# A change to a kernel

A Trainium2 kernel in Tile. Each change is traced through the code before it is run; then its result is given, and at the end why.

## The inputs

From the reference program:

~~~python
D_MODEL = 1024
BATCH = 1
SEQ = 256
DEPTH = 1
GRID_W = 64
CTX_LEN = 256
EPS = 1e-6
GLA_HEADS = 4
GLA_DK = 64
GLA_DV = 128
GLA_RANK = 16
GLA_TAU = 16.0
GLA_CHUNK = 64
GLA_QK_W = GLA_HEADS * GLA_DK
GLA_V_W = GLA_HEADS * GLA_DV
MLA_HEADS = 8
MLA_Q_RANK = 256
MLA_KV_RANK = 128
MLA_NOPE = 64
MLA_ROPE = 32
MLA_V = 64
MLA_QK = MLA_NOPE + MLA_ROPE
MLA_SCALE = MLA_QK ** -0.5
ROPE_BASE = 10000.0
Q_BLOCK = 128
N_EXPERTS = 32
TOP_K = 4
D_FF = 1024
SWIGLU_LIMIT = 7.0
SWIGLU_ALPHA = 1.702
IN_SPLITS = (GLA_QK_W, GLA_QK_W, GLA_V_W, GLA_V_W, GLA_RANK, GLA_RANK,
             MLA_Q_RANK, MLA_KV_RANK, MLA_ROPE, D_MODEL, D_MODEL)
D_IN = sum(IN_SPLITS)
kernel_name = "hybrid_gla_mla_moe_diffusion_block"
~~~

The reference program's inputs, by name, type and shape:

~~~text
x: float32 [1, 256, 1024]
c: float32 [1, 1024]
ctx: float32 [1, 256, 1024]
c_ctx: float32 [1024]
w_mod: float32 [1, 1024, 6144]
b_mod: float32 [1, 6144]
g_pre_mix: float32 [1, 1024]
g_post_mix: float32 [1, 1024]
g_pre_ffn: float32 [1, 1024]
g_post_ffn: float32 [1, 1024]
w_in: float32 [1, 1024, 4032]
gla_w_a2_f: float32 [1, 16, 256]
gla_b_a_f: float32 [1, 256]
gla_w_a2_b: float32 [1, 16, 256]
gla_b_a_b: float32 [1, 256]
gla_g_norm: float32 [1, 128]
mla_g_q: float32 [1, 256]
mla_w_uq: float32 [1, 256, 768]
mla_g_kv: float32 [1, 128]
mla_w_uk: float32 [1, 128, 512]
mla_w_uv: float32 [1, 128, 512]
w_br_gla: float32 [1, 512, 1024]
w_br_mla: float32 [1, 512, 1024]
w_out: float32 [1, 1024, 1024]
router_w: float32 [1, 1024, 32]
router_b: float32 [1, 32]
w_gate: float32 [1, 32, 1024, 1024]
b_gate: float32 [1, 32, 1024]
w_up: float32 [1, 32, 1024, 1024]
b_up: float32 [1, 32, 1024]
w_down: float32 [1, 32, 1024, 1024]
b_down: float32 [1, 32, 1024]
~~~

## The kernel

This version passes the check below. Parts that the changes do not touch are left out, as marked.

~~~python
from contextlib import ExitStack
import concourse.bass as bass
import concourse.tile as tile
from concourse import mybir
from concourse.bass import ds, ts
from concourse._compat import with_exitstack
F32 = mybir.dt.float32
F32R = mybir.dt.float32r
BF16 = mybir.dt.bfloat16
I32 = mybir.dt.int32
U32 = mybir.dt.uint32
AF = mybir.ActivationFunctionType
ALU = mybir.AluOpType
PSUM = bass.MemoryType.PSUM
D = 1024
EPS = 1e-6
NE = 32
SLOTS = 64
MORE = 32
EB = 2
# ... lines 21 to 30 left out
def _cols(table):
    at, n = {}, 0
    for name, w in table:
        at[name] = (n, w)
# ... lines 35 to 40 left out
class Ring:
    def __init__(self, nc, sources, follow=None):
        self.nc, self.sources, self.follow = nc, sources, follow
        self.pools, self.slots = [], 0
        self.loaded, self.issued, self.taken, self.freed = {}, 0, 0, 0
        self.order, self.last = [], None
    def add(self, pool, tag, bufs, times=1):
        self.order += [(pool, tag, bufs)] * times
        self.slots = len(self.order)
    def pump(self, most=None):
        last = min(len(self.sources), self.freed + self.slots, self.issued + (most or len(self.sources)))
        while self.issued < last:
            i = self.issued
            pool, tag, bufs = self.order[i % self.slots]
            shape, src = self.sources[i]
# ... lines 56 to 64 left out
    def take(self):
        v = self.loaded.pop(self.taken)
        self.taken += 1
        return v
# ... lines 69 to 71 left out
class Slots:
    def __init__(self, nc, pool, plan):
        self.nc, self.pool, self.plan = nc, pool, list(plan)
        self.views, self.slot, self.last = {}, {}, {}
        self.busy = set()
    def pump(self, most=None):
        left = []
        waiting = set(self.busy)
        for name, tag, shape, src in self.plan:
            if tag in waiting or most == 0:
                waiting.add(tag)
# ... lines 83 to 86 left out
            waiting.add(tag)
# ... lines 88 to 94 left out
    def take(self, name):
        return self.views.pop(name)
# ... lines 97 to 100 left out
def block_kernel(ctx: ExitStack, tc: tile.TileContext, a, out):
# ... lines 102 to 107 left out
    const = ctx.enter_context(tc.tile_pool(name="const", bufs=1))
    ring_z = ctx.enter_context(tc.tile_pool(name="ring_z", bufs=1))
    ring_a = ctx.enter_context(tc.tile_pool(name="ring_a", bufs=1))
# ... lines 111 to 138 left out
    ring = Slots(nc, ring_a, [(n, "wa" + t, *loads[n]) for n, t in plan])
    def follow(ins, prev):
        if prev is not None:
            tc.add_manual_dep(ins.ins, prev.ins.name,
                              mybir.DependencyInfo(mybir.DependencyClass.NoSync, mybir.DependencyReason.DATA),
                              reason="in the order of use")
    src = []
    for e in range(NE):
        for n in ("w_gate", "w_up", "w_down"):
            for c in range(2):
# ... lines 149 to 151 left out
                elif e == NE - 1 and n == "w_up":
                    shape, w = rows_of(a[n][e], c)
# ... lines 154 to 157 left out
    def ahead(pool, tag, dma):
        moe.add(pool, tag, 1)
        moe.last = dma
# ... lines 161 to 166 left out
    def mm(o, l, r, start, stop):
        nc.tensor.matmul(o, l, r, start=start, stop=stop)
# ... lines 169 to 177 left out
    def zbank(name, shape=(128, 512)):
        return psz.tile(list(shape), F32, tag="z", bufs=4, name=name)
    def bank(name, shape=(128, 512)):
        return ps.tile(list(shape), F32, tag="b", bufs=3, name=name)
    def mbank(name, shape=(128, 512)):
        return ps.tile(list(shape), F32, tag="m", bufs=1, name=name)
    ws_cm, wsp = pool("ws")
    pre_cm, pre = pool("pre")
    def C(name):
        if name in CST:
            o, w = CST[name]
            return cst[:, o:o + w]
        o, w = TAB[name]
        return tab[:, o:o + w]
    def ptile(name, shape, dt=F32):
        return pre.tile(shape, dt, tag=name, name=name)
# ... lines 194 to 212 left out
    hs = [[p.tile([128, 8, 256], F32R, tag=f"h{i}" + t, name=f"h{i}" + t) for t in "hl"] for i, p in enumerate((hxp, pre))]
# ... lines 214 to 247 left out
    one = const.tile([128, 32], F32, name="one")
    nc.vector.memset(one, 1.0)
    sums = ring_z.tile([128, 4096], F32, tag="wz0", name="sums")
    low = sums[:, 2048:].rearrange("p (i s n) -> p i s n", i=2, s=2)
    sums = dict(f=sums[:, :2048], g=sums[:, 2048:])
    def mod_part(name, jj, done=True):
        c, acc, first = int(name[1]), sums[name[0]], name[1] == "0" and jj == 0
# ... lines 255 to 257 left out
        for n in range(2):
            v, to = w[:, ts(n, 1024)], acc[:, ts(n, 1024)]
# ... lines 260 to 272 left out
        for jj in range(4):
            nc.tensor.transpose(pt[:, jj], ms[:, ts(jj, 128)], C("ident"))
# ... lines 275 to 286 left out
    def split(src, p, tag, bufs=2, w=1024, eng=None):
        shape = list(src.shape)
# ... lines 289 to 291 left out
        hi, lo = (p.tile([128, w], F32R, tag=tag + t, bufs=bufs, name=tag + t)[:, :n] for t in "hl")
        if len(shape) == 3:
            hi = hi.rearrange("p (a b) -> p a b", a=shape[1])
            lo = lo.rearrange("p (a b) -> p a b", a=shape[1])
# ... lines 296 to 300 left out
        for _ in range(n):
# ... lines 302 to 325 left out
        for half in range(2):
# ... lines 327 to 337 left out
    def modulated(k):
# ... lines 339 to 345 left out
        for i in range(2):
            hi, lo = (v[:, k] for v in hs[i])
            nc.vector.tensor_sub(lo, t[:, i], hi.bitcast(F32))
    for s in range(4):
# ... lines 350 to 352 left out
        for g in range(2):
            p = bank(f"pht{s}{g}", (128, 4, 128))
            for k in range(4):
                nc.tensor.transpose(p[:, k], xt[s][:, ts(4 * g + k, 128)], C("ident"))
            to = xnT(s // 2, 4 * g, 4)[:, :, ts(s % 2, 128)]
# ... lines 358 to 360 left out
    def weights(k):
        if k % 2 == 0:
            parts[k // 2] = [wsp.tile([128, 2, 512], F32R, tag="ws" + t, bufs=2, name="ws" + t) for t in "hl"]
        hi, lo = (t[:, k % 2] for t in parts[k // 2])
        nc.scalar.copy(hi, w0[:, k])
        yield
        nc.vector.tensor_sub(lo, w0[:, k], hi.bitcast(F32))
        yield
# ... lines 369 to 427 left out
    for _ in z:
# ... lines 429 to 479 left out
    def cols_steps(w, c, outs, eng=None):
        hi, lo = split(w[:, :, ts(c, 128)], wsp, "ws", eng=eng)
# ... lines 482 to 487 left out
        for _ in cols_steps(w, c, outs):
            pass
    def tok_steps(w, c0, n, outs, j0, step, per_bank=1):
        hi, lo = split(w[:, j0:j0 + step, c0:c0 + n], wsp, "ws")
        yield
        for jj in range(step):
# ... lines 494 to 501 left out
    def work():
# ... lines 503 to 515 left out
        w2 = ring.take("p2")
# ... lines 517 to 606 left out
            nc.tensor.transpose(p[:, k], pe[:, ts(k, 128)], C("ident"))
# ... lines 608 to 629 left out
                nc.tensor.transpose(p[:, k, ts(s, 128)], zk[:, s, ts(k, 128)], C("ident"))
# ... lines 631 to 653 left out
        nc.scalar.activation(pe, p, AF.Exp, bias=mx[:, 0:1], accum_out=mx[:, 1:2])
# ... lines 655 to 681 left out
        for d, jj in ((0, 0), (1, 1)):
# ... lines 683 to 698 left out
    sel = const.tile([128, 32], BF16, name="selb")
# ... lines 700 to 702 left out
    bias = sums["f"].rearrange("p (a b) -> p a b", a=2)
# ... lines 704 to 722 left out
        for _ in range(n):
# ... lines 724 to 728 left out
        for _ in range(pool):
# ... lines 730 to 761 left out
    def decays(t):
        p = bank(f"p_cum{t}", (128, 2, 2, 128))
        for d in range(2):
            for pr in range(2):
                mm(p[:, d, pr], la[:, t, 256 * d + 128 * pr:256 * d + 128 * pr + 128],
                   C("cumb" if d else "cumf"), True, True)
# ... lines 768 to 770 left out
        nc.scalar.activation(e2, p, AF.Exp, scale=-1.0)
        p = bank(f"p_rev{t}", (128, 2, 256))
        for d in range(2):
            mm(p[:, d], C("revb" if d else "revf"), la[:, t, 256 * d:256 * d + 256], True, True)
# ... lines 775 to 778 left out
        for c in range(2):
            r = slice(64 * c, 64 * c + 64)
            nc.vector.tensor_mul(kx[t][c][r], er[r], zk[r, t:t + 1].to_broadcast([64, 2, 256]))
        return e1, e2
    ee = [decays(0)]
    Q(1, "g1:0")
    ee.append(decays(1))
# ... lines 786 to 788 left out
    Q(1, "g1:1")
    def states(i):
        ps_ = []
        for d in range(2):
# ... lines 793 to 795 left out
            ps_.append((p, c))
        for d, (p, c) in enumerate(ps_):
            last = 64 * (c % 2) + (63 if d == 0 else 0)
            for pr in range(2):
                nc.vector.scalar_tensor_tensor(st[:, c + 1 - 2 * d, d, pr], st[:, c, d, pr],
                                               ee[c // 2][0][:, d, pr, last:last + 1], p[:, d, pr],
                                               op0=ALU.mult, op1=ALU.add)
    def queries(t):
        for d in range(2):
            for i in range(2):
                r = slice(64 * i, 64 * i + 64)
# ... lines 807 to 817 left out
    pos, ats, ons, ros = {}, {}, {}, {}
    def scores(t, d):
        if d == 0:
            pos[t] = bank(f"po{t}", (128, 4, 128))
        for pr in range(2):
            p = bank(f"p_at{t}{d}{pr}", (128, 2, 128))
            mm(p, ee[t][1][:, d, pr], qx[d][:, pr].rearrange("p a b -> p (a b)"), True, True)
            at = ats[pr] = gla.tile([128, 2, 128], F32, tag="at", bufs=2, name=f"at{t}{d}{pr}")
            m = C("cumb" if d else "cumf")
            nc.vector.scalar_tensor_tensor(at, p, 16.0, m.unsqueeze(1).to_broadcast([128, 2, 128]),
                                           op0=ALU.mult, op1=ALU.mult)
    def inner(t, d):
        for pr in range(2):
            for i in range(2):
                hd = 2 * pr + i
                mm(pos[t][:, hd], ats[pr][:, i], gv[:, t, ts(hd, 128)], d == 0 and hd == 0, False)
    def outer(t):
        po = pos[t]
# ... lines 836 to 842 left out
    def norm(t):
# ... lines 844 to 846 left out
        for hd in range(4):
            nc.scalar.activation(ons[t][:, hd], pos[t][:, hd], AF.Square, accum_out=so[:, hd:hd + 1])
        rstd(ros[t], so, 128)
    def normed_o(t):
        nc.vector.tensor_mul(ons[t], pos[t], ros[t].unsqueeze(2).to_broadcast([128, 4, 128]))
    def outputs(t):
        p = bank(f"p_og{t}", (128, 4, 128))
        for hd in range(4):
            nc.tensor.transpose(p[:, hd], ons[t][:, hd], C("ident"))
        o32 = gla.tile([128, 4, 128], F32, tag="er", bufs=2, name=f"o32{t}")
        def store():
            nc.vector.scalar_tensor_tensor(o32, p, P("gnorm"), sg[:, :, ts(t, 128)], op0=ALU.mult, op1=ALU.mult)
            nc.scalar.copy(og[0][:, :, ts(t, 128)], o32)
            nc.vector.tensor_sub(og[1][:, :, ts(t, 128)], o32, og[0][:, :, ts(t, 128)].bitcast(F32))
        later.append(store)
# ... lines 862 to 869 left out
    Q(1, "g2:0")
    norm(0)
    scores(1, 0)
    Q(1, "g2:1")
# ... lines 874 to 887 left out
    nc.vector.tensor_scalar(ltb, C("revbc"), 16.0, None, op0=ALU.mult)
    nc.vector.memset(oneb, 1.0)
    nc.vector.tensor_copy(sel, C("sel"))
    Q(1, pool=2)
    ring.done("g2")
    fA, fB = mods
    p = zbank("p_rc")[:, :32]
    for j in range(8):
        mm(p, fB[:, 0, j:j + 1].to_broadcast([128, 128]), rw[:, j], j == 0, j == 7)
    Q(1, pool=2)
    nc.vector.tensor_add(rb, rb, p)
    nc.vector.tensor_mul(rw, rw, fA[:, 0].unsqueeze(2).to_broadcast([128, 8, 32]))
# ... lines 900 to 906 left out
    ahead(ring_b, "wb0", None)
# ... lines 908 to 910 left out
    for _ in pool_steps:
        pass
    ahead(ring_b, "wb1", None)
    ring.done("g3")
# ... lines 915 to 920 left out
    def row_all(dst, k, mk):
        for n in range(2):
            p = mk("p_row")
            g = 32 * (2 * k + n)
            mm(p, C("ident")[:, g:g + 1].to_broadcast([128, 128]), rows, True, True)
            nc.scalar.copy(dst[:, ts(n, 512)], p)
    late = ctx.enter_context(tc.tile_pool(name="late", bufs=1, side="right", reuse_waits="tile"))
    op_cm, opl = pool("outp", side="right", reuse_waits="tile")
    bd = late.tile([128, D], F32, name="bd")
    nc.sync.dma_start(bd[:32], a["b_down"])
    x1 = late.tile([128, 2, D], F32, name="x1")
    for t in range(2):
        nc.sync.dma_start(x1[:, t], a["x"][ts(t, 128)])
    gta = opl.tile([128, D], F32, name="gta")
    meh = opl.tile([128, 8, 256], F32R, name="meh")
    mel = opl.tile([128, 8, 256], F32R, name="mel")
    for b, o, name in ((1, om, "w_br_mla"), (0, og, "w_br_gla")):
        w = w_br.pop(name, None) or ring.take(name)
        for c in range(4):
            hi, lo = w_br.pop(4 * (1 - b) + c, None) or split(w[:, :, ts(c, 256)], wsp, "ws")
            p = zbank(f"p_br{c}{b}", (128, 2, 256))
            for i in range(2):
                for k in range(4):
                    mm3(p[:, i], (hi[:, k, ts(i, 128)], lo[:, k, ts(i, 128)]),
# ... lines 945 to 947 left out
            with tc.issue_after(last_e.ins):
                nc.scalar.activation(v, v, AF.Sigmoid)
            nc.vector.tensor_mul(v, v, p)
            if b == 0:
                nc.vector.tensor_add(v, v, zm[1][:, 2 * c:2 * c + 2])
                nc.scalar.copy(meh[:, 2 * c:2 * c + 2], v)
                nc.vector.tensor_sub(mel[:, 2 * c:2 * c + 2], v, meh[:, 2 * c:2 * c + 2].bitcast(F32))
        ring.done(name)
        if b:
            ahead(ring_b, "wb2", None)
            ahead(ring_z, "wz0", None)
    row_all(gta, 0, mbank)
    comb = late.tile([128, 2, 32], F32, name="comb")
    maskb = late.tile([128, 2, 32], BF16, name="maskb")
    posm = late.tile([128, 2, 32], F32, name="posm")
    mx = late.tile([128, 2, 8], F32, name="mx")
    ix = late.tile([128, 2, 8], U32, name="ix")
    ixf = late.tile([128, 2, 4], F32, name="ixf")
    iota = C("iota")
    sx = late.tile([128, 8], F32, name="sx")
    rx = late.tile([128, 8], F32, name="rx")
    r2 = [late.tile([128, 1], F32, name=f"r2_{t}") for t in range(2)]
    zero = late.tile([128, 1], BF16, name="zero")
    nc.vector.memset(zero, 0.0)
    eq = [late.tile([128, 32, 4], F32, name=f"eq{t}") for t in range(2)]
    sm = [late.tile([128, 8], F32, name=f"sm{t}") for t in range(2)]
    def softmax(t, step):
        v = sm[t]
        if step == 0:
            nc.vector.tensor_scalar(v[:, 4:5], mx[:, t, 0:1], -1.0, None, op0=ALU.mult)
            nc.scalar.activation(v[:, 0:4], mx[:, t, 0:4], AF.Exp, bias=v[:, 4:5], accum_out=v[:, 5:6])
        else:
            nc.vector.reciprocal(v[:, 6:7], v[:, 5:6])
            nc.vector.tensor_scalar(v[:, 0:4], v[:, 0:4], v[:, 6:7], None, op0=ALU.mult)
            nc.vector.tensor_mul(eq[t], eq[t], v[:, 0:4].unsqueeze(1).to_broadcast([128, 32, 4]))
            nc.vector.tensor_reduce(comb[:, t], eq[t], axis=mybir.AxisListType.X, op=ALU.add)
    wo = [ring.take("wo0"), ring.take("wo1")]
    pos = [[zbank(f"p_out{t}{n}") for n in range(2)] for t in range(2)]
# ... lines 986 to 988 left out
    def part(k):
        if k not in parts:
            src = wo[k // 4][:, k % 4]
            if k in (4, 5):
                hi, lo = (pre.tile([128, 1024], F32R, tag=("om", "og")[k - 4] + n, name=f"wo{k}{n}") for n in "hl")
                nc.scalar.copy(hi, src)
                nc.vector.tensor_sub(lo, src, hi.bitcast(F32))
                parts[k] = hi, lo
            else:
                parts[k] = split(src, wsp, "ws")
        return parts[k]
    def out_mm(k, t, n):
        hi, lo = part(k)
        mm3(pos[t][n], (meh[:, k, ts(t, 128)], mel[:, k, ts(t, 128)]), (hi[:, ts(n, 512)], lo[:, ts(n, 512)]),
            k == 0, k == 7)
    def rstd2(dst, h):
        nc.vector.tensor_scalar(dst, h[:, 0:1], h[:, 1:2], EPS, op0=ALU.add, op1=ALU.add)
        nc.gpsimd.tensor_tensor(dst, dst, C("nhalf")[:, :1], op=ALU.pow)
    vs, hTs = {}, {}
    def normed(t, n):
        if n == 0:
            vs[t] = opl.tile([128, D], F32, tag="v", bufs=2, name=f"v{t}")
        v = vs[t]
        nc.scalar.activation(v[:, ts(n, 512)], pos[t][n], AF.Square, scale=D ** -0.5, accum_out=sx[:, 2 * t + n:2 * t + n + 1])
        if n == 1:
            rstd2(rx[:, t:t + 1], sx[:, 2 * t:2 * t + 2])
        nc.vector.tensor_mul(v[:, ts(n, 512)], pos[t][n], gta[:, ts(n, 512)])
    def residual(t):
        v = vs[t]
        for n in range(2):
            nc.vector.scalar_tensor_tensor(x1[:, t, ts(n, 512)], v[:, ts(n, 512)], rx[:, t:t + 1], x1[:, t, ts(n, 512)],
                                           op0=ALU.mult, op1=ALU.add)
    def turned(t):
        hT = hTs[t] = opl.tile([128, 8, 128], F32, tag="hT", bufs=2, name=f"h2T{t}")
        ps_ = [bank(f"p_h2T{t}{g}", (128, 4, 128)) for g in range(2)]
        for g in range(2):
            for k in range(4):
                nc.tensor.transpose(ps_[g][:, k], x1[:, t, ts(4 * g + k, 128)], C("ident"))
        nc.scalar.copy(hT[:, :4], ps_[0])
        (nc.vector.tensor_copy if t else nc.scalar.copy)(hT[:, 4:], ps_[1])
    def square(t, g):
        nc.scalar.activation(vs[t][:, ts(g, 512)], x1[:, t, ts(g, 512)], AF.Square, scale=D ** -0.5,
# ... lines 1031 to 1036 left out
    lgs = [late.tile([128, 32], F32, name=f"lg{t}") for t in range(2)]
    def best(t, p):
        lg = lgs[t]
        nc.vector.scalar_tensor_tensor(lg, p, r2[t], rb, op0=ALU.mult, op1=ALU.add)
        nc.vector.max(mx[:, t], lg)
        nc.vector.max_index(ix[:, t], mx[:, t], lg)
        nc.vector.tensor_scalar(ixf[:, t], ix[:, t, :4], 1.0, None, op0=ALU.add)
    def choose(t):
        nc.vector.tensor_tensor(eq[t], iota[:, :32].unsqueeze(2).to_broadcast([128, 32, 4]),
                                ixf[:, t].unsqueeze(1).to_broadcast([128, 32, 4]), op=ALU.is_equal)
        with nc.allow_low_precision(reason="0 or 1"):
            nc.vector.tensor_reduce(maskb[:, t], eq[t], axis=mybir.AxisListType.X, op=ALU.add)
# ... lines 1049 to 1051 left out
    def warm(n):
        for _ in range(n):
            mm(pw, zero.to_broadcast([128, 128]), zero.to_broadcast([128, 512]), True, True)
# ... lines 1055 to 1057 left out
                out_mm(k, t, n)
    for n in range(2):
        for k in range(4, 8):
            out_mm(k, 0, n)
        normed(0, n)
    residual(0)
    for k in range(4, 8):
        out_mm(k, 1, 0)
    normed(1, 0)
    turned(0)
    square(0, 0)
    for k in range(4, 8):
        out_mm(k, 1, 1)
    normed(1, 1)
    square(0, 1)
    rstd2(r2[0], sx[:, 4:6])
    p0 = logits(0)
    warm(5)
    residual(1)
    best(0, p0)
    square(1, 0)
    turned(1)
    square(1, 1)
    rstd2(r2[1], sx[:, 6:8])
    p1 = logits(1)
    choose(0)
    softmax(0, 0)
    best(1, p1)
    choose(1)
    softmax(1, 0)
    close(psz_cm)
    pa_cm, psa = pool("ps_acc", space=PSUM, reuse_waits="tile")
    acc = [[psa.tile([128, 512], F32, tag=f"acc{t}{n}", name=f"acc{t}{n}") for n in range(2)] for t in range(2)]
    for t in range(2):
        for n in range(2):
            mm(acc[t][n], zero.to_broadcast([128, 128]), zero.to_broadcast([128, 512]), True, False)
    warm(4)
    p = bank("p_pos", (128, 3, 32))
    mm(p[:, 0], ltb, maskb[:, 0], True, True)
    mm(p[:, 1], ltb, maskb[:, 1], True, False)
    mm(p[:, 1], oneb, maskb[:, 0], False, True)
    mm(p[:, 2], oneb, maskb[:, 0], True, False)
# ... lines 1100 to 1106 stand in the diff
    def bankb(name, shape=(128, 512), tag="b"):
        return psb.tile(list(shape), F32, tag=tag, bufs=2, name=name)
    close(op_cm)
    close(pre_cm)
    close(ws_cm)
    rings = {"a": ring_a}
    for n in "cde":
        rings[n] = ctx.enter_context(tc.tile_pool(name="ring_" + n, bufs=1, reuse_waits="tile"))
    mo = ctx.enter_context(tc.tile_pool(name="moe", bufs=1, side="right", reuse_waits="tile"))
    for t in RING_E.split():
        moe.add(rings[t[0]], "w" + t, 1)
# ... lines 1118 to 1145 stand in the diff
        nc.vector.tensor_copy(xg[1], p[:, 256:])
        yield
        for n in range(2):
            p = bankb(f"p_xT{n}", (128, 2, 128))
            for b in range(2):
                nc.tensor.transpose(p[:, b], xg[n][:, ts(b, 128)], C("ident"))
            for b in range(2):
                for h in range(2):
                    j = 4 * h + 2 * n + b
                    to, src = X[:, j, ds(SLOTS * i, SLOTS)], p[:, b, ts(h, SLOTS)]
                    if b:
                        nc.scalar.activation(to, src, AF.Identity, bias=fB[:, 0, j:j + 1], scale=fA[:, 0, j:j + 1])
# ... lines 1158 to 1197 stand in the diff
        p = bankb("p_xT", (128, 2, rep, MORE))
        for b in range(2):
            nc.tensor.transpose(p[:, b], xg[:, ts(b, 128)], C("ident"))
        X = mo.tile([128, 8, MORE], F32, tag="X" + tag, name="X")
        Xv = X.rearrange("p (q b) s -> p b q s", b=2)
# ... lines 1203 to 1262 stand in the diff
        nt = slots // 16
        p = bankb("p_aT", (128, nt, 128), tag="b" if tag else "g")
        for k in range(nt):
            nc.tensor.transpose(p[:, k], u[:, ts(k, 128)], C("ident"))
# ... lines 1267 to 1295 stand in the diff
    first = gather_one(X, G, 0)
    next(first)
    tf = late.tile([1, 32, 6], F32, name="tf")
# ... lines 1299 to 1376 stand in the diff
            nc.vector.tensor_copy(cbT[:32], p[:32])
            for t in range(2):
                for n in range(2):
# ... lines 1380 to 1407 stand in the diff
    def finish(t, n):
        o, x, r = v[t][:, ts(n, 512)], x1[:, t, ts(n, 512)], rx[:, 4 * t:4 * t + 1]
        if t or n:
            nc.vector.scalar_tensor_tensor(o, o, r, x, op0=ALU.mult, op1=ALU.add)
        else:
            nc.gpsimd.tensor_add(o, o, x)
        nc.sync.dma_start(out[ts(t, 128), ts(n, 512)], o)
    def scaled(t, n):
        nc.vector.tensor_mul(v[t][:, ts(n, 512)], acc[t][n], gtf[:, ts(n, 512)])
    for n in range(2):
        for t in range(2):
            q, r = sx[:, 4 * t:4 * t + 2], rx[:, 4 * t:4 * t + 1]
            jx = mo.tile([128, 512], F32, tag="s" if n else "g", name=f"jf{t}{n}")
            nc.scalar.activation(jx, acc[t][n], AF.Square, accum_out=q[:, n:n + 1])
            if n:
                nc.vector.tensor_add(r, q[:, 0:1], q[:, 1:2])
                rstd(r, r, D)
            if not (n and t):
                scaled(t, n)
    nc.scalar.activation(v[0][:, :512], v[0][:, :512], AF.Identity, scale=rx[:, 0:1])
    finish(0, 1)
    scaled(1, 1)
    finish(0, 0)
    for n in range(2):
        finish(1, n)
    tc_out.__exit__(None, None, None)
    close(pb_cm)
    close(pa_cm)
def _constants():
    import numpy as np
    f = np.float32
    n = 128
    u, t = np.arange(n)[:, None], np.arange(n)[None, :]
    same = (u // 64) == (t // 64)
    c = {}
    c["ident"] = np.eye(n)
    c["cumf"] = (same & (u <= t)) / 16.0
    c["cumb"] = (same & (u >= t)) / 16.0
    c["revf"] = (same & (u > t)) / 16.0
    c["revb"] = (same & (u < t)) / 16.0
    c["revfc"] = (u > t) / 16.0
    c["revbc"] = (u < t) / 16.0
    c["ones"] = np.full((n, n), 1 / 16.0)
    c["iota"] = np.broadcast_to(np.arange(1, 97), (n, 96))
    sel = np.zeros((n, 32))
    for k in range(96):
        sel[k, k % 32] = 1
    c["sel"] = sel
    c["sel2"] = np.stack([np.arange(n) % 32 == k for k in range(2)], axis=1)
    c["nhalf"] = np.full((n, 8), -0.5)
    c["bounds"] = np.broadcast_to(np.arange(SLOTS, 256, MORE) + 0.5, (n, 6))
# ... lines 1459 to 1461 left out
    for ch in range(32):
        pos = (tok // 64 if ch < 16 else tok % 64).astype(f)
        ang[ch] = pos * inv[ch % 8]
# ... lines 1465 to 1487 left out
    return [np.concatenate([np.asarray(c[k], f).reshape(n, -1) for k, _ in t], axis=1) for t in (_CST, _TAB)]
SWAP = [ch + 8 if ch % 16 < 8 else ch - 8 for ch in range(32)]
def _layout(i):
# ... lines 1491 to 1498 left out
    d["cc"] = np.stack([g["c"][0].reshape(128, 8), g["c_ctx"].reshape(128, 8)], axis=-1)
# ... lines 1500 to 1502 left out
    d["pc"] = np.concatenate([col(v) for v in (g["g_pre_mix"][0], m[0], m[1], g["g_pre_ffn"][0], m[3], m[4],
                                               g["mla_g_q"][0], g["mla_g_kv"][0], g["gla_g_norm"][0])], axis=1)
# ... lines 1505 to 1509 left out
    p0 = np.concatenate([w[:, 1536:1568], zero, kr, kr, w[:, 1824:1952], w[:, 1568:1824]], axis=1)
# ... lines 1511 to 1521 left out
    q = np.concatenate([nope, rope, sw], axis=-1)
    q[:, 1::2] = np.concatenate([rope, sw, nope], axis=-1)[:, 1::2]
    d["w_uq"] = q.reshape(2, 128, 4, 256).transpose(2, 1, 0, 3)
    d["w_uk"], d["w_uv"] = g["mla_w_uk"][0], g["mla_w_uv"][0]
    for n in ("w_br_gla", "w_br_mla", "w_out", "w_gate", "w_up", "w_down", "b_down"):
# ... lines 1527 to 1531 left out
def kernel(**inputs):
# ... lines 1533 to 1536 left out
    a = {n: nc.dram_tensor(f"in_{n}_dram", v.shape, mybir.dt.from_np(v.dtype), kind="ExternalInput").ap()
# ... lines 1538 to 1543 left out
~~~

## The check

Each version is built for the chip and then run in the instruction-level simulator with its race detector on. The run must end, and the outputs must be finite and agree with the reference within bounds. A version can fail by a data race, a semaphore race, a deadlock, NaN or inf, wrong values, a read of memory that it has not written, or a refusal by the build. The simulator fills memory that was never written with NaN and refuses most reads of bytes that still belong to an earlier tile. Tile gives a tile its slot at its first write; tiles of one tag take their slots in the order in which the code first writes them, while other ready work may be reordered; a deadlock over slots is found when the kernel is built. The race detector takes semaphore waits and drains, with what follows from them, as order. Queue order serves between TensorE's matmuls and transposes, except in the row-tile case below; on another engine it does not order a compute instruction's write after an earlier compute instruction's read, whatever the distance. It also counts as data races, when nothing orders them, two engines on one PSUM bank and 32-partition quadrant, reads included; two matmuls from different row tiles of one tiling mode into one bank and quadrant; and two Pool instructions in which different Q7 cores both read or both write the same 16 partitions, the cores being counted from each operand's start partition. A wait on an engine's compute instruction covers its earlier compute instructions. Most reads of SBUF or PSUM bytes last written under another tensor's name are refused, padding included.

## Change 1, to the kernel above

~~~diff
--- before.py
+++ after.py
@@ -1100,7 +1100,7 @@
     mm(p[:, 2], oneb, maskb[:, 1], False, True)
     nc.vector.scalar_tensor_tensor(posm, p[:, 0:2], 1.0, maskb, op0=ALU.add, op1=ALU.mult)
     count = late.tile([1, 32], F32, name="count")
-    trips = late.tile([1, 32], I32, name="trips")
+    trips = late.tile([1, 40], I32, name="trips")
     nc.scalar.copy(count, p[0:1, 2])
     close(ps_cm)
     pb_cm, psb = pool("ps_moe", space=PSUM, side="right", reuse_waits="tile")
@@ -1118,28 +1118,28 @@
     ring = moe
     ring.pump()
     loaded = ring.last
+    def slot_ids(at, slots):
+        return iota[:, at:at + slots].unsqueeze(1).to_broadcast([128, 128 // slots, slots])
     def select(G, i, e):
         for t in range(2):
-            nc.vector.tensor_scalar(G[:, t, i], iota[:, :SLOTS], posm[:, t, e:e + 1], r2[t], op0=ALU.is_equal, op1=ALU.mult)
-    def gather(X, G, i, ne):
-        c = slice(SLOTS * i, SLOTS * (i + ne))
-        for g in range(2):
-            p = bankb("p_xg", (128, 4, SLOTS * ne))
-            for k in range(4):
-                for t in range(2):
-                    mm(p[:, k], x1[:, t, ts(4 * g + k, 128)], G[:, t, i:i + ne].rearrange("p a b -> p (a b)"), t == 0, t == 1)
-            for k in range(4):
-                j = 4 * g + k
-                if k % 2:
-                    nc.scalar.activation(X[:, j, c], p[:, k], AF.Identity, bias=fB[:, 0, j:j + 1], scale=fA[:, 0, j:j + 1])
-                else:
-                    nc.vector.tensor_scalar(X[:, j, c], p[:, k], fA[:, 0, j:j + 1], fB[:, 0, j:j + 1],
-                                            op0=ALU.mult, op1=ALU.add)
+            nc.vector.tensor_scalar(G[:, t, i], slot_ids(0, SLOTS), posm[:, t, e:e + 1], r2[t], op0=ALU.is_equal, op1=ALU.mult)
+    def gather(X, G, g):
+        p = bankb("p_xg", (128, 4, SLOTS * EB))
+        for k in range(4):
+            for t in range(2):
+                mm(p[:, k], x1[:, t, ts(4 * g + k, 128)], G[:, t, :, 0], t == 0, t == 1)
+        for k in range(4):
+            j = 4 * g + k
+            if k % 2:
+                nc.scalar.activation(X[:, j], p[:, k], AF.Identity, bias=fB[:, 0, j:j + 1], scale=fA[:, 0, j:j + 1])
+            else:
+                nc.vector.tensor_scalar(X[:, j], p[:, k], fA[:, 0, j:j + 1], fB[:, 0, j:j + 1],
+                                        op0=ALU.mult, op1=ALU.add)
     def gather_one(X, G, i):
         p = bankb("p_xg")
         for t in range(2):
             for q in range(2):
-                mm(p[SLOTS * q:SLOTS * q + SLOTS], G[:, t, i], x1[:, t, ts(q, 512)], t == 0, t == 1)
+                mm(p[SLOTS * q:SLOTS * q + SLOTS], G[:, t, i, 0], x1[:, t, ts(q, 512)], t == 0, t == 1)
         yield
         xg = [mo.tile([128, 512], F32, tag=n, name="xg")[:, :256] for n in "su"]
         nc.scalar.copy(xg[0], p[:, :256])
@@ -1158,40 +1158,37 @@
                     else:
                         nc.vector.tensor_scalar(to, src, fA[:, 0, j:j + 1], fB[:, 0, j:j + 1], op0=ALU.mult, op1=ALU.add)
         yield
-    def weights(es):
-        n = SLOTS + MORE
-        W = mo.tile([128, 2, EB, n], F32, tag="W", name="W")
-        for t in range(2):
-            for i, e in enumerate(es):
-                nc.vector.tensor_scalar(W[:, t, i], iota, posm[:, t, e:e + 1], comb[:, t, e:e + 1],
-                                        op0=ALU.is_equal, op1=ALU.mult)
-        p = bankb("p_sw", (128, EB, 2, 128))
+    def flat2(v):
+        return v.rearrange("p a b -> p (a b)")
+    def slot_weights(G, es):
+        p = bankb("p_wt", (128, EB))
+        for i, e in enumerate(es):
+            for t in range(2):
+                mm(p[:, i:i + 1], flat2(G[:, t, i]), combr[:, t, e:e + 1], t == 0, t == 1)
+        wt = mo.tile([128, EB], F32, tag="wt", bufs=2, name="wt")
+        nc.vector.tensor_copy(wt, p)
+        return wt
+    def slot_tokens(G):
+        p = bankb("p_st", (128, EB, 2, 128))
         for i in range(EB):
             for t in range(2):
-                nc.tensor.transpose(p[:n, i, t], W[:, t, i], C("ident"))
-        S = mo.tile([128, EB, 2, 128], F32, tag="S", bufs=2, name="S")
-        nc.scalar.copy(S[:n], p[:n])
+                mm(p[:, i, t], flat2(G[:, t, i]), C("ident"), True, True)
+        S = mo.tile([128, EB, 2, 128], F32R, tag="S", bufs=2, name="S")
+        nc.vector.tensor_scalar(S, p, 0.0, None, op0=ALU.is_gt)
         return S
     def block_tiles():
-        return (mo.tile([128, 2, EB, SLOTS], F32, tag="G", name="G"),
+        return (mo.tile([128, 2, EB, 128 // SLOTS, SLOTS], F32, tag="G", name="G"),
                 mo.tile([128, 8, EB * SLOTS], F32, tag="X", bufs=2, name="X"))
-    def prepare(es):
-        G, X = block_tiles()
-        for i, e in enumerate(es):
-            select(G, i, e)
-        gather(X, G, 0, EB)
-        return X, weights(es)
-    def more_gather(e, at, tag="1", pos=None):
+    def more_gather(at, posm, tag="1"):
         rep = 128 // MORE
-        G = mo.tile([128, 2, MORE], F32, tag="G" + tag, name="G")
+        G = mo.tile([128, 2, rep, MORE], F32, tag="G" + tag, name="G")
         for t in range(2):
-            at_ = posm[:, t, e:e + 1] if pos is None else pos[:, t]
-            nc.vector.tensor_scalar(G[:, t], iota[:, at:at + MORE], at_, r2[t], op0=ALU.is_equal, op1=ALU.mult)
+            nc.vector.tensor_scalar(G[:, t], slot_ids(at, MORE), posm[:, t], r2[t], op0=ALU.is_equal, op1=ALU.mult)
         yield None
         p = bankb("p_xg", (128, D // rep))
         for t in range(2):
             for q in range(rep):
-                mm(p[MORE * q:MORE * q + MORE], G[:, t], x1[:, t, ts(q, D // rep)], t == 0, t == 1)
+                mm(p[MORE * q:MORE * q + MORE], G[:, t, 0], x1[:, t, ts(q, D // rep)], t == 0, t == 1)
         xg = mo.tile([128, 512], F32, tag="s", name="xg")[:, :D // rep]
         nc.vector.tensor_copy(xg, p)
         yield None
@@ -1203,60 +1200,51 @@
         A, B = (m[:, 0].rearrange("p (q b) -> p b q", b=2).unsqueeze(3).to_broadcast([128, 2, rep, MORE]) for m in (fA, fB))
         nc.vector.tensor_mul(Xv, p, A)
         nc.vector.tensor_add(Xv, Xv, B)
-        yield X
-    def more_weights(e, at, pos):
-        W = mo.tile([128, 2, MORE], F32, tag="W2", name="W")
+        yield G, X
+    def more_weights(G, comb):
+        p = bankb("p_w1", (128, 1))
         for t in range(2):
-            nc.vector.tensor_scalar(W[:, t], iota[:, at:at + MORE], pos[:, t], comb[:, t, e:e + 1],
-                                    op0=ALU.is_equal, op1=ALU.mult)
-        p = bankb("p_sw", (128, 2, 128))
+            mm(p, flat2(G[:, t]), comb[:, t], t == 0, t == 1)
+        w = mo.tile([128, 1], F32, tag="w1", name="w1")
+        nc.vector.tensor_copy(w, p)
+        return w
+    def more_tokens(G):
+        p = bankb("p_s1", (128, 2, 128))
         for t in range(2):
-            nc.tensor.transpose(p[:MORE, t], W[:, t], C("ident"))
-        S = mo.tile([128, 2, 128], F32, tag="S2", name="S")
-        nc.scalar.copy(S[:MORE], p[:MORE])
-        return S[:MORE]
-    def project(k, p, e, X, o, W, slots, steps=None):
+            mm(p[:, t], flat2(G[:, t]), C("ident"), True, True)
+        S = mo.tile([128, 2, 128], F32, tag="S1", name="S1")
+        nc.vector.tensor_scalar(S, p, 0.0, None, op0=ALU.is_gt)
+        return S
+    def project(k, p, of, X, o, W, slots, steps=None):
         ng = 128 // slots
         width = D // ng
         for h in range(ng):
-            mm(p[slots * h:slots * h + slots], sel[:, e:e + 1].to_broadcast([128, slots]),
+            mm(p[slots * h:slots * h + slots], of.to_broadcast([128, slots]),
                RB[:, k, ts(h, width)], True, False)
-        for c in range(2):
-            for jj in range(4):
-                if steps and 4 * c + jj in (3, 6):
-                    steps.append(next(steps[0]))
-                for h in range(ng):
-                    mm(p[slots * h:slots * h + slots], X[:, 4 * c + jj, ds(o, slots)],
-                       W[2 * k + c][:, jj, ts(h, width)], False, c == 1 and jj == 3)
-    def gated(pg, g):
+        for j in range(8):
+            if steps and j in (3, 6):
+                steps.append(next(steps[0]))
+            w = W(2 * k + j // 4, j % 4)
+            for h in range(ng):
+                mm(p[slots * h:slots * h + slots], X[:, j, ds(o, slots)], w[:, ts(h, width)], False, j == 7)
+    def gated(pg, g, w):
         s = mo.tile([128, 512], F32, tag="s", name="s")[:, :g.shape[1]]
         nc.vector.tensor_scalar(g, pg, LIMIT, None, op0=ALU.min)
         nc.scalar.activation(s, g, AF.Sigmoid, scale=ALPHA)
-        nc.vector.tensor_mul(g, g, s)
+        nc.vector.scalar_tensor_tensor(g, g, w, s, op0=ALU.mult, op1=ALU.mult)
     def upped(pu, g, u):
         nc.vector.tensor_scalar(u, pu, LIMIT, -LIMIT, op0=ALU.min, op1=ALU.max)
         nc.vector.scalar_tensor_tensor(u, u, 1.0, g, op0=ALU.add, op1=ALU.mult)
-    def main_gate(e, X, o, W, steps=None):
-        p = bankb("p_gate", tag="g")
-        project(0, p, e, X, o, W, SLOTS, steps)
-        g = mo.tile([128, 512], F32, tag="g", name="g")
-        gated(p, g)
+    def more_gate(of, X, W, w):
+        p = bankb("p_g1", (128, 256))
+        project(0, p, of, X, 0, W, MORE)
+        g = mo.tile([128, 256], F32, tag="g1", name="g1")
+        gated(p, g, w)
         return g
-    def main_up(e, X, o, W, g):
-        p = bankb("p_up", tag="g")
-        project(1, p, e, X, o, W, SLOTS)
-        u = mo.tile([128, 512], F32, tag="u", name="u")
-        upped(p, g, u)
-        return u
-    def more_gate(e, X, W, g):
-        p = bankb("p_g1", (128, 256))
-        project(0, p, e, X, 0, W, MORE)
-        gated(p, g)
-        return g
-    def more_up(e, X, W, g, tag="1"):
+    def more_up(of, X, W, g):
         p = bankb("p_u1", (128, 256))
-        project(1, p, e, X, 0, W, MORE)
-        u = mo.tile([128, 256], F32, tag="u" + tag, name="u1")
+        project(1, p, of, X, 0, W, MORE)
+        u = mo.tile([128, 256], F32, tag="u1", name="u1")
         upped(p, g, u)
         return u
     def turn(u, slots, tag=""):
@@ -1267,29 +1255,57 @@
         aT = mo.tile([128, nt, 128], F32, tag="aT" + tag, name="aT")
         nc.scalar.copy(aT, p)
         return aT
-    def down(aT, W, slots, y, at=0, half=None, c=None):
+    def down(aT, w_of, slots, n, name, tag):
         ng = 128 // slots
         nt = slots // 16
-        w = (D if c is None else 512) // ng
-        p = [bankb("p_y", (128, w), tag="g" if slots == SLOTS else "b")] * ng
-        if c is not None and slots == SLOTS:
-            p[1] = bankb("p_y1", (128, w))
+        w = n // ng
+        p = bankb(name, (128, w), tag=tag)
         for k in range(8):
-            if half and k == 4:
-                next(half)
-            Wk = W[4 + k // 4][:, k % 4] if c is None else W[4 + c][:, k]
+            Wk = w_of(k)
             for h in range(ng):
-                mm(p[h][slots * h:slots * h + slots], aT[:, k % nt, ts(k // nt, slots)], Wk[:, ts(h, w)], k == 0, k == 7)
-        for h in range(ng):
-            to, src = y[at:at + slots, ds((c or 0) * 512 + w * h, w)], p[h][slots * h:slots * h + slots]
-            if h % 2:
-                nc.vector.tensor_copy(to, src)
-            else:
-                nc.scalar.copy(to, src)
-    def scatter(S, y, last, tokens=(0, 1), halves=(0, 1)):
+                mm(p[slots * h:slots * h + slots], aT[:, k % nt, ts(k // nt, slots)], Wk[:, ts(h, w)], k == 0, k == 7)
+        return p
+    def scatter(S, ys, slots, n, at=0, last=False, tokens=(0, 1)):
+        ng = 128 // slots
+        w = n // ng
         for t in tokens:
-            for n in halves:
-                mm(acc[t][n], S[:, t], y[:, ts(n, 512)], False, last)
+            for k, y in enumerate(ys):
+                for h in range(ng):
+                    r, c = slice(slots * h, slots * h + slots), at + w * h
+                    mm(acc[t][c // 512][:, ds(c % 512, w)], S[r, t], y[r], False, last and k == len(ys) - 1)
+    def halves(p, c=0):
+        hi, lo = (mo.tile([128, 512], F32R, tag="y" + n, name="y" + n)[:, ds(256 * c, p.shape[1])] for n in "hl")
+        nc.scalar.copy(hi, p)
+        nc.vector.tensor_sub(lo, p, hi.bitcast(F32))
+        return hi, lo
+    def more_down(S, aT, w_of, n, at, last=False):
+        p = down(aT, w_of, MORE, n, "p_y1", "b")
+        y = mo.tile([128, 256], F32, tag="y1", name="y1")[:, :p.shape[1]]
+        nc.scalar.copy(y, p)
+        scatter(S, [y], MORE, n, at)
+    def crowded():
+        with tc.If(worst > 1):
+            with tc.For_i(0, NE, 1) as ev:
+                one_e = ds(ev, 1)
+                rv = nc.values_load(trips[:1, one_e], min_val=0, max_val=(256 - SLOTS) // MORE)
+                pe = mo.tile([128, 2, 1], F32, tag="pe", name="pe")
+                ce = mo.tile([128, 2, 1], F32, tag="ce", name="ce")
+                se = mo.tile([128, 1], BF16, tag="se", name="se")
+                nc.vector.tensor_scalar(pe, posm[:, :, one_e], -float(SLOTS), None, op0=ALU.add)
+                nc.vector.tensor_copy(ce, combr[:, :, one_e])
+                nc.vector.tensor_copy(se, sel[:, one_e])
+                with tc.For_i(1, rv, 1):
+                    def rows_from(w, r):
+                        t = mo.tile([128, D], F32, tag="wx", name="wx")
+                        nc.sync.dma_start(t, a[w].rearrange("e (k p) n -> k p e n", p=128)[r][:, one_e].rearrange("p e n -> p (e n)"))
+                        return t
+                    nc.vector.tensor_scalar(pe, pe, -float(MORE), None, op0=ALU.add)
+                    G2, X2 = list(more_gather(0, pe))[-1]
+                    w2 = more_weights(G2, ce)
+                    def of(c, j):
+                        return rows_from(("w_gate", "w_up")[c // 2], 4 * (c % 2) + j)
+                    u2 = more_up(se, X2, of, more_gate(se, X2, of, w2))
+                    more_down(more_tokens(G2), turn(u2, MORE, "1"), lambda k: rows_from("w_down", k), D, 0)
     todo, gtf = None, bd
     G, X = block_tiles()
     select(G, 0, 0)
@@ -1299,78 +1315,83 @@
     nc.vector.tensor_tensor(tf, count.unsqueeze(2).to_broadcast([1, 32, 6]),
                             C("bounds")[:1].unsqueeze(1).to_broadcast([1, 32, 6]), op=ALU.is_gt)
     nc.vector.tensor_reduce(count, tf, axis=mybir.AxisListType.X, op=ALU.add)
-    nc.vector.tensor_copy(trips, count)
-    steps = [more_gather(0, SLOTS)]
+    nc.vector.tensor_copy(trips[:, :32], count)
+    most = late.tile([1, 1], F32, name="most")
+    nc.vector.tensor_reduce(most, count, axis=mybir.AxisListType.X, op=ALU.max)
+    nc.vector.tensor_copy(trips[:, 32:33], most)
+    steps = [more_gather(SLOTS, posm[:, :, 0:1])]
     next(steps[0])
     next(first)
     next(first)
     softmax(0, 1)
     softmax(1, 1)
+    combr = late.tile([128, 2, 32], F32, name="combr")
+    rr = late.tile([128, 2], F32, name="rr")
+    for t in range(2):
+        nc.vector.reciprocal(rr[:, t:t + 1], r2[t])
+        nc.vector.tensor_scalar(combr[:, t], comb[:, t], rr[:, t:t + 1], None, op0=ALU.mult)
+    select(G, 1, 1)
     chain.__exit__(None, None, None)
     ctx.enter_context(tc.manual_schedule(engines={E.PE}))
+    def blocks(e, ins=None):
+        with ExitStack() as es:
+            if ins is not None:
+                es.enter_context(tc.issue_after(ins))
+            return nc.values_load(trips[:1, e:e + 1], min_val=0, max_val=(256 - SLOTS) // MORE)
     for e in range(NE):
         i = e % EB
         if e and i == 0:
-            X, S = batch
-        W = [ring.take() for _ in range(6)]
-        def blocks(ins=None):
-            with ExitStack() as es:
-                if ins is not None:
-                    es.enter_context(tc.issue_after(ins))
-                return nc.values_load(trips[:1, e:e + 1], min_val=0, max_val=(256 - SLOTS) // MORE)
-        ahead, early = e < 1, e < 5
-        rv = blocks(None if e else loaded.ins)
+            X, S, wt = batch
+        Ws = [ring.take() for _ in range(6)]
+        def W(c, j):
+            return Ws[c][:, j]
+        ahead = early = e == 0
+        rv = blocks(e, None if e else loaded.ins)
+        of = sel[:, e:e + 1]
         def more_first():
-            X1 = steps[-1] if ahead else list(more_gather(e, SLOTS))[-1]
-            g1 = mo.tile([128, 2, 128], F32, tag="aT1", name="g1").rearrange("p a b -> p (a b)")
-            return X1, more_gate(e, X1, W, g1)
-        def even_more():
-            with tc.If(rv > 1):
-                pe = mo.tile([128, 2, 1], F32, tag="pe", name="pe")
-                nc.vector.tensor_scalar(pe, posm[:, :, e:e + 1], -float(SLOTS), None, op0=ALU.add)
-                with tc.For_i(1, rv, 1):
-                    nc.vector.tensor_scalar(pe, pe, -float(MORE), None, op0=ALU.add)
-                    X2 = list(more_gather(e, 0, "2", pe))[-1]
-                    S2 = more_weights(e, 0, pe)
-                    g2 = more_gate(e, X2, W, mo.tile([128, 2, 128], F32, tag="aT2", name="g2").rearrange("p a b -> p (a b)"))
-                    aT2 = turn(more_up(e, X2, W, g2, "2"), MORE, "2")
-                    y2 = mo.tile([128, D], F32, tag="y2", name="y2")[:MORE]
-                    for c in (0, 1) if e == NE - 1 else (None,):
-                        down(aT2, W, MORE, y2, c=c)
-                    scatter(S2, y2, False)
-        g = main_gate(e, X, SLOTS * i, W, steps if ahead else None)
+            G1, X1 = steps[-1] if ahead else list(more_gather(SLOTS, posm[:, :, e:e + 1]))[-1]
+            return G1, X1, more_gate(of, X1, W, more_weights(G1, combr[:, :, e:e + 1]))
+        p = bankb("p_gate", tag="g")
+        project(0, p, of, X, SLOTS * i, W, SLOTS, steps if ahead else None)
+        if e == 0:
+            wt = slot_weights(G, [0, 1])
+        g = mo.tile([128, 512], F32, tag="g", name="g")
+        gated(p, g, wt[:, i:i + 1])
         if early:
             with tc.If(rv > 0):
-                X1, g1 = more_first()
-            even_more()
+                G1, X1, g1 = more_first()
             ring.done(2)
-            rv = blocks(ring.last.ins)
-        if e == NE - 1:
-            scatter(*todo, False, [0])
-        u = main_up(e, X, SLOTS * i, W, g)
+            rv = blocks(e, ring.last.ins)
+        p = bankb("p_up", tag="g")
+        project(1, p, of, X, SLOTS * i, W, SLOTS)
+        u = mo.tile([128, 512], F32, tag="u", name="u")
+        upped(p, g, u)
         with tc.If(rv > 0):
             if not early:
-                X1, g1 = more_first()
-            u1 = more_up(e, X1, W, g1)
-        if not early:
-            even_more()
+                G1, X1, g1 = more_first()
+            u1 = more_up(of, X1, W, g1)
         ring.done(2 if early else 4)
-        y = mo.tile([128, D], F32, tag="y", name="y")
-        nc.gpsimd.memset(y[SLOTS:SLOTS + MORE], 0.0)
-        for t in range(2):
-            if 0 < e < NE - 1 or t and e:
-                scatter(*todo, False, [t])
-            if t == (e == NE - 1):
-                aT = turn(u, SLOTS)
-        nxt = None
+        if e:
+            scatter(*todo)
+        following = list(range(e - i + EB, e - i + 2 * EB))
+        if e and following[0] < NE:
+            if i == 0 or e == 1:
+                Gn, Xn = block_tiles()
+                for k, f in enumerate(following):
+                    select(Gn, k, f)
+                gather(Xn, Gn, 0)
+            if i == 1:
+                gather(Xn, Gn, 1)
+        aT = turn(u, SLOTS)
         if e == 0:
-            S = weights([0, 1])
-            select(G, 1, 1)
+            S = slot_tokens(G)
             nxt = gather_one(X, G, 1)
-            next(nxt)
-            next(nxt)
+            for _ in range(3):
+                next(nxt)
+        if i == 1 and following[0] < NE:
+            batch = Xn, slot_tokens(Gn), slot_weights(Gn, following)
         if e == 9:
-            cbT = mo.tile([128, 2, 128], F32, tag="aT2", name="cbT")
+            cbT = mo.tile([128, 2, 128], F32, tag="aT1", name="cbT")
             p = bankb("p_cbT", (128, 2, 128))
             for t in range(2):
                 nc.tensor.transpose(p[:32, t], comb[:, t], C("ident"))
@@ -1380,28 +1401,26 @@
                     mm(acc[t][n], cbT[:32, t], bd[:32, ts(n, 512)], False, False)
         if e == 11:
             row_all(gtf, 1, bankb)
-        if e == 1 or e > 1 and i == 0 and e + EB < NE:
-            batch = prepare(list(range(e - i + EB, e - i + 2 * EB)))
-        todo = (S[:SLOTS + MORE, i], y[:SLOTS + MORE])
-        def more_down(c):
-            down(a1T, W, MORE, y, SLOTS, c=c)
         if e < NE - 1:
-            down(aT, W, SLOTS, y, half=nxt)
+            def w_of(k):
+                return Ws[4 + k // 4][:, k % 4]
+            todo = S[:, i], halves(down(aT, w_of, SLOTS, D, "p_y", "g")), SLOTS, D
             with tc.If(rv > 0):
-                a1T = turn(u1, MORE, "1")
-                more_down(None)
+                more_down(more_tokens(G1), turn(u1, MORE, "1"), w_of, D, 0)
         else:
-            def first_half():
-                yield scatter(*todo, True, halves=[0])
-            down(aT, W, SLOTS, y, c=0)
-            with tc.If(rv > 0):
-                a1T = turn(u1, MORE, "1")
-                more_down(0)
-            down(aT, W, SLOTS, y, c=1, half=first_half())
-            with tc.If(rv > 0):
-                more_down(1)
-            scatter(*todo, True, halves=[1])
+            for c in range(2):
+                def w_of(k, c=c):
+                    return Ws[4 + c][:, k]
+                ys = halves(down(aT, w_of, SLOTS, 512, f"p_y{c}", "b" if c else "g"), c)
+                with tc.If(rv > 0):
+                    if c == 0:
+                        S1, a1T = more_tokens(G1), turn(u1, MORE, "1")
+                    more_down(S1, a1T, w_of, 512, 512 * c)
+                scatter(S[:, i], ys, SLOTS, 512, 512 * c, True)
         ring.done(2)
+        if e == 2:
+            worst = nc.values_load(trips[:1, 32:33], min_val=0, max_val=(256 - SLOTS) // MORE)
+            crowded()
     v = [mo.tile([128, D], F32, tag="X", bufs=2, name=f"v{t}") for t in range(2)]
     tc_out = tc.manual_schedule(engines={E.DVE, E.Activation, E.Pool})
     tc_out.__enter__()
~~~

### Trace

1. The hunks, in order.
- `trips` grows to [1, 40]; column 32 is new.
- `select` writes G[:, t, i] as [128, 2, 64] through `slot_ids`; `gather` does one group g per call; `gather_one` reads G[:, t, i, 0].
- `weights` and `prepare` go; `slot_weights` (PSUM "b", tag "wt") and `slot_tokens` (S, now F32R) come; G tiles gain a repeat dim.
- `more_weights`, `more_tokens` (tags "w1", "S1"); `project` takes `of` and a function W; `gated` multiplies by w.
- `down` returns one PSUM tile; `scatter` issues `128 // slots` matmuls on partition ranges r; `halves` and `crowded` are new, and `more_down` is rewritten.
- `most`, `combr`, `rr` are new; the expert loop is reordered; cbT moves to tag "aT1"; `crowded()` runs after e == 2.

2. Do the slot weights come out right? G[tok, t, i, rep, s] equals r2[tok] where posm equals s+1. `combr = comb / r2`, so `mm(p[:, i:i + 1], flat2(G[:, t, i]), combr[:, t, e:e + 1], ...)` gives comb at partition 64·rep + s. `project` puts slot s of column half h at partition 64h + s, so w matches g for both halves. In bank p_wt the group for i = 0 ends before the start of i = 1 clears the bits, and the data stays. `combr` is written after `softmax(1, 1)` and before `slot_weights` at e = 0. The moved `select(G, 1, 1)` completes G before that read.

3. Is S the right one-hot? `mm(p[:, i, t], flat2(G[:, t, i]), C("ident"), True, True)` is the transpose of G, positive where a token sits in a slot, and `is_gt` 0 gives 1. p_st holds 2·2·128 = 512 fp32, one bank. All 128 partitions of S are written, so S[r, t] is defined for both r.

4. What does `down` leave? For slots = 64, n = 1024: ng = 2, w = 512, and partitions 64h..64h+63 hold output columns 512h onward. Each h has its own start in its own quadrants. The Trainium skill, "PSUM — Partial Sum Buffer", gives the zero region as bank × written quadrants, so the two groups stay independent. These are column tiles, with operands on all 128 partitions.

5. Which banks does `scatter` hit in the main path, e < 31? `todo` has slots = 64, n = 1024, at = 0. h = 0: r = 0:64, c = 0, acc[t][0]. h = 1: r = 64:128, c = 512, acc[t][1]. The two row tiles go to different tiles, so to different banks. At e = 1 the sequence is t = 0, 1; k = hi, lo; h = 0, 1. acc[t][0] gets row tile 0 and acc[t][1] gets row tile 64 throughout this path.

6. And for the last expert? `scatter(S[:, i], ys, SLOTS, 512, 512 * c, True)` has ng = 2, w = 256.
- c = 0, h = 0: r = 0:64, column 0, output acc[t][0][:, 0:256].
- c = 0, h = 1: r = 64:128, column 256, output acc[t][0][:, 256:512].
- c = 1: columns 512 and 768, both in acc[t][1].

The operands `S[r, t]` and `y[r]` start at partitions 0 and 64. The Trainium skill, "TensorE: Matmul & The Clock Gate", takes the row tile position from where the operands start, and it records matmuls of distinct row groups running concurrently. So these are two row tiles of one 64-row mode. The output has M = 128, so both write all four quadrants of the same bank.

7. Does anything order the two? They are neighbours in the inner `for h` loop of `scatter`, with no instruction between them. `last` only sets the stop flag. The acc tile is shared and both are TensorE matmuls, so TensorE queue order is all that Tile gives them. The check does not accept queue order across row tiles. The PSUM page's warning fits: different row tiles may not use one bank at once, and software must synchronise them. The removed code used `mm(acc[t][n], S[:, t], y[:, ts(n, 512)], ...)` from partition 0 only. This scatter lies outside any `tc.If`, so the conflict is met on every input.

8. Is the overflow path hit earlier? `more_down(..., D, 0)` calls `scatter(S, [y], MORE, n, at)` with ng = 4, w = 256. c = 0, 256, 512, 768: rows 0:32 and 32:64 go to acc[t][0], rows 64:96 and 96:128 to acc[t][1]. That is the same conflict in the 32-row mode. It runs when an expert has more than 64 tokens; the mean is 256·4/32 = 32, so it depends on the data, and it may come as early as e = 0.

9. Do the single slots deadlock?
- Tag "G": G is last read at e = 0 by `slot_tokens` and `gather_one`. At e = 1 Gn is made, gathered twice and read by `batch`. At e = 2 the next Gn comes, and it is read through e = 3. Each write follows the earlier tile's last read.
- Tag "X", bufs 2: X(0,1) and Xn(2,3) fill both slots; Xn(4,5) is first written at e = 2, after e = 1's `project`.
- Tag "S", bufs 2: S(4,5) is written at e = 3 and takes the slot of S(0,1), last read by the scatter at e = 2.
- "yh"/"yl": `scatter(*todo)` precedes the next `halves`. At e = 31 the c = 0 scatter precedes the second `halves`.
- "g" PSUM: gate, up and p_y rotate over two slots, each evacuated in turn.
- At e = 30, following[0] = 32, so nothing is prepared.

No cycle shows.

10. Reads before writes? `trips[:, 32:33]` is written from `most` before `worst` loads it, and columns 33..39 are never read. Each c reads only the `ds(256 * c, 256)` view it wrote. G1 is written before the loop for e = 0 and under the same `rv > 0` otherwise. cbT shares "aT1" with tiles made in later `If` blocks, after its matmuls at e = 9.

11. Operands and the build. S, hi and lo are all F32R and written by compute engines; `more_down` pairs F32 with F32. GpSimd loses its memset and gains nothing. `crowded` nests two `For_i` with register-offset reads and DMAs. Whether the builder accepts these, and a 32-row tile at partition 96, is not shown in the printed lines. Space: "y" (4 KiB), "y2", "W" and the "2" tags go; "yh", "yl", "wx", "g1", "y1" and "S1" come. The total cannot be formed.

12. Weighing. Values, slots and first writes close. A build refusal is possible but rests on nothing printed. The row-tile conflict in acc is certain at e = 31 and possible earlier through `more_down`. The forecast is a data race: two matmuls from different row tiles into one PSUM bank and quadrant.

Verdict before the run: it fails with a data race (chance of passing: 12 in 100).

### Result

The version failed with a data race.

~~~text
PsumBankConflict: PSUM bank conflict (core 0): PE WRITE(acc00_2845) and the earlier PE WRITE(acc00_2845) both use PSUM bank 0, partitions 0-31, and nothing orders them: the earlier instruction is PE instruction #1884 and engine PE is only synchronized with PE instructions through #1883. PSUM collision: two Tensor Engine matmuls from different row tiles (stationary operands at SBUF partitions 0 and 32, tiling mode 32x128) write the same PSUM bank quadrant (partitions 0-127 and 0-127) without ordering. The PE array runs different row tiles of one tiling mode concurrently; on trn2 this is NRT error 1004 (PSUM_COLLISION) at 4 or more fp32 columns per matmul and silently wrong sums at 1-2 columns.
Prior Instruction I-3253 :  PE Matmult wait:S[Activation_49]>=219 out=[dt.float32@acc00_2845_set:[[512, 128], [1, 256]]] in=[dt.float32@y1_3251_set:[[256, 32], [1, 256]], dt.float32@S1_3211_set:[[256, 32], [1, 128]]] start_tensor_calc=False stop_tensor_calc=False tile_size=(32, 128) tile_position=(0, 0) 
Current Instruction I-3254 :  PE Matmult out=[dt.float32@acc00_2845_set+256:[[512, 128], [1, 256]]] in=[dt.float32@y1_3251_set+8192:[[256, 32], [1, 256]], dt.float32@S1_3211_set+8192:[[256, 32], [1, 128]]] start_tensor_calc=False stop_tensor_calc=False tile_size=(32, 128) tile_position=(32, 0) 
~~~

## Trying a fix

Step 8 found this fault: `more_down` with `MORE` rows calls `scatter`, whose first pair, I-3253 and I-3254 (PE #1884), takes `S1` and `y1` at partitions 0 and 32 and writes columns 0 and 256 of `acc00`. Steps 6 and 7 name the same slip at the last expert. A repair must give each bank one row tile, or the full array, in both places.

~~~diff
--- before.py
+++ after.py
@@ -1266,14 +1266,20 @@
                 mm(p[slots * h:slots * h + slots], aT[:, k % nt, ts(k // nt, slots)], Wk[:, ts(h, w)], k == 0, k == 7)
         return p
-    def scatter(S, ys, slots, n, at=0, last=False, tokens=(0, 1)):
-        ng = 128 // slots
-        w = n // ng
+    def scatter(S, ys, n, at=0, last=False, tokens=(0, 1)):
+        ng = n // 512
+        rows, w = 128 // ng, 512
         for t in tokens:
             for k, y in enumerate(ys):
                 for h in range(ng):
-                    r, c = slice(slots * h, slots * h + slots), at + w * h
+                    r, c = slice(rows * h, rows * h + rows), at + w * h
                     mm(acc[t][c // 512][:, ds(c % 512, w)], S[r, t], y[r], False, last and k == len(ys) - 1)
-    def halves(p, c=0):
-        hi, lo = (mo.tile([128, 512], F32R, tag="y" + n, name="y" + n)[:, ds(256 * c, p.shape[1])] for n in "hl")
+    def spread(p, m):
+        ng, w = m.shape[1], p.shape[1]
+        y = mo.tile([128, 512], F32, tag="s", name="ysp")
+        nc.vector.tensor_mul(y.rearrange("p (h w) -> p h w", h=ng), p.unsqueeze(1).to_broadcast([128, ng, w]),
+                             m.unsqueeze(2).to_broadcast([128, ng, w]))
+        return y
+    def halves(p):
+        hi, lo = (mo.tile([128, 512], F32R, tag="y" + n, name="y" + n) for n in "hl")
         nc.scalar.copy(hi, p)
         nc.vector.tensor_sub(lo, p, hi.bitcast(F32))
@@ -1281,7 +1287,6 @@
     def more_down(S, aT, w_of, n, at, last=False):
         p = down(aT, w_of, MORE, n, "p_y1", "b")
-        y = mo.tile([128, 256], F32, tag="y1", name="y1")[:, :p.shape[1]]
-        nc.scalar.copy(y, p)
-        scatter(S, [y], MORE, n, at)
+        y = spread(p, rowm[:, 0:2] if n == D else rowm[:, 4:8])
+        scatter(S, [y], n, at)
     def crowded():
         with tc.If(worst > 1):
@@ -1328,4 +1333,9 @@
     combr = late.tile([128, 2, 32], F32, name="combr")
     rr = late.tile([128, 2], F32, name="rr")
+    rowm = late.tile([128, 8], F32, name="rowm")
+    for o, h in ((2, 2), (4, 4)):
+        nc.vector.tensor_reduce(rowm[:, o:o + h], C("ident").rearrange("p (h r) -> p h r", h=h),
+                                axis=mybir.AxisListType.X, op=ALU.add)
+    nc.vector.tensor_add(rowm[:, 0:2], rowm[:, 4:6], rowm[:, 6:8])
     for t in range(2):
         nc.vector.reciprocal(rr[:, t:t + 1], r2[t])
@@ -1405,5 +1415,5 @@
             def w_of(k):
                 return Ws[4 + k // 4][:, k % 4]
-            todo = S[:, i], halves(down(aT, w_of, SLOTS, D, "p_y", "g")), SLOTS, D
+            todo = S[:, i], halves(down(aT, w_of, SLOTS, D, "p_y", "g")), D
             with tc.If(rv > 0):
                 more_down(more_tokens(G1), turn(u1, MORE, "1"), w_of, D, 0)
@@ -1412,10 +1422,10 @@
                 def w_of(k, c=c):
                     return Ws[4 + c][:, k]
-                ys = halves(down(aT, w_of, SLOTS, 512, f"p_y{c}", "b" if c else "g"), c)
+                ys = halves(spread(down(aT, w_of, SLOTS, 512, f"p_y{c}", "b" if c else "g"), rowm[:, 2:4]))
                 with tc.If(rv > 0):
                     if c == 0:
                         S1, a1T = more_tokens(G1), turn(u1, MORE, "1")
                     more_down(S1, a1T, w_of, 512, 512 * c)
-                scatter(S[:, i], ys, SLOTS, 512, 512 * c, True)
+                scatter(S[:, i], ys, 512, 512 * c, True)
         ring.done(2)
         if e == 2:
~~~

Masked column blocks let one 512-column matmul serve each bank: row tile 0 for `acc[t][0]`, 64 for `acc[t][1]`, and all 128 rows at the last expert, so no bank meets two row tiles of one mode. The masks add 8 columns in `late`, while tag "y1" goes. Tag "s" gains a user, freed by matmuls that come earlier in PE order. Risks are the nested loops of `crowded`, a space total that cannot be formed, and faults the race hid. Chance of passing: 66 in 100.

The patched version passed the check.

The pass confirms that the patch cures the fault, at the overflow path and the last expert together, though neither hunk was tested alone and the patched version was not run on a chip. "I-3253 and I-3254 (PE #1884)" misplaces a number: #1884 is the earlier instruction, I-3253. It gives up the narrow row-split matmuls on these paths for wider ones that partly multiply zeros, with a masking multiply. "A repair must give each bank one row tile, or the full array" is too strict: a semaphore wait between the two matmuls would also order them. "Freed by matmuls" holds for tag "s" in `more_down` only; at the last expert the main path's "ysp" is freed by the copy and the subtraction in `halves`. The printed lines show no other place to mend.

## Why change 1 failed

The rule comes from the message and the Trainium skill, "PSUM — Partial Sum Buffer", alike: different row tiles must not write one bank × quadrant at once. With 256 columns per matmul a chip would raise error 1004 as well (not run). Before the change every scatter read its operands from partition 0, in the main and the overflow path alike, so no bank met a second row tile.

The trace in hindsight. Steps 6, 7 and 8 hold. Step 12 leaned on the certain conflict at e = 31; the run took an overflow branch and met step 8's conflict first, so the e = 31 pair was not reported. The patched version lacks both. The runs settle step 11's open points: the failing version was built with the nested loops, the space and the 32-row tile at partition 96, and the patched version's build passed too. Step 9's list for the PSUM tag "g" is incomplete: the p_aT of `turn(u, SLOTS)` takes a slot there too, between up and p_y.

To carry over. When a change slices matmul operands by partition range in a loop, list each matmul's output bank for every call's parameters, conditional paths included; two row tiles of one tiling mode that write one bank and quadrant need a change that removes the pair, such as separate banks, one row tile per bank or a full-height contraction in their place, or a wait or an explicit drain that orders one after the other.
